# A change to a kernel

A Trainium2 kernel in raw Bass. Each change is traced through the code before it is run; then its result is given, and at the end why.

## The inputs

From the reference program:

~~~python
D_MODEL = 2048
BATCH = 1
SEQ = 256
DEPTH = 1
N_HEADS = 8
N_KV_HEADS = 2
HEAD_DIM = 128
ATTN_WIDTH = N_HEADS * HEAD_DIM
KV_WIDTH = N_KV_HEADS * HEAD_DIM
ROPE_THETA = 500000.0
ROPE_FRACTION = 4
IDX_HEADS = 16
IDX_DIM = 64
TOPK_MAX = 256
Q_BLOCK = 128
POOL_GROUPS = 4
POOL_WINDOWS = (2, 4, 8, 16)
POOL_WIDTH = D_MODEL - ATTN_WIDTH
POOL_GROUP_DIM = POOL_WIDTH // POOL_GROUPS
MIX_WIDTH = ATTN_WIDTH + POOL_WIDTH
N_EXPERT_GROUPS = 4
EXPERTS_PER_GROUP = 8
N_EXPERTS = N_EXPERT_GROUPS * EXPERTS_PER_GROUP
EXPERT_TOPK = 2
D_EXPERT = 512
NORM_EPS = 1e-6
PROJ_SPLITS = (ATTN_WIDTH, KV_WIDTH, KV_WIDTH, IDX_HEADS * IDX_DIM, IDX_DIM, IDX_HEADS, POOL_WIDTH)
PROJ_WIDTH = sum(PROJ_SPLITS)
DEPTH_2 = 2
BLOCK = 128
LRU_WIDTH = 1024
LRU_BLOCKS = 8
LRU_BLOCK_DIM = LRU_WIDTH // LRU_BLOCKS
CONV_WIDTH = 4
LRU_C = 8.0
SWA_Q_HEADS = 16
SWA_KV_HEADS = 2
SWA_HEAD_DIM = 64
SWA_GROUP = SWA_Q_HEADS // SWA_KV_HEADS
SWA_WIDTH = SWA_Q_HEADS * SWA_HEAD_DIM
WINDOW = 128
def setup_inputs(seed=0):
    out = dict(first_inputs(seed))
    for name, value in second_inputs(seed + 1).items():
        if name != "x":
            out[name + "_2"] = value
    return out
def setup_inputs(seed=0):
    import zlib
    import numpy as np
    out = dict(_drawn_inputs(seed))
    spreads = {}
    factors = {'norm1_g': 5.511,
     'q_norm_g': 8.0,
     'k_norm_g': 8.0,
     'pool_scale': 5.719,
     'norm2_g': 3.677,
     'l0_gate_x_b_2': 64.0,
     'l0_gate_a_b_2': 64.0,
     'l0_sinks_2': 7.796,
     'l1_q_norm_2': 8.0,
     'l1_kv_norm_2': 8.0,
     'l1_lambda_q1_2': 21.667,
     'l1_lambda_q2_2': 17.362,
     'l1_subln_2': 36.375,
     'l0_conv_b_2': 3.555}
    for name, (base, spread) in spreads.items():
        noise = np.random.default_rng([zlib.crc32(name.encode()), seed]).standard_normal(out[name].shape)
        drawn = base * np.exp(spread * noise) if base else spread * noise
        out[name] = __import__('jax').numpy.asarray(drawn.astype(out[name].dtype))
    for name, factor in factors.items():
        out[name] = (out[name] * factor).astype(out[name].dtype)
    return out
~~~

## The kernel

This version passes the check below. Parts that the changes do not touch are left out, as marked.

~~~python
from contextlib import ExitStack
import numpy as np
import concourse.bass as bass
from concourse import mybir
ALU = mybir.AluOpType
ACT = mybir.ActivationFunctionType
AX = mybir.AxisListType
F32 = mybir.dt.float32
F32R = mybir.dt.float32r
I32 = mybir.dt.int32
P = 128
D = 2048
S = 256
NT = S // P
KD = D // P
EPS = 1e-6
UNIT = 2048
HALF = UNIT // 2
LAND = (9, 7)
PARTS = 4
SLOTS = 12
NEG = -1.0e38
TAKEN = -3.0e38
N_EXPERTS, N_GROUPS, PER_GROUP, DE = 32, 4, 8, 512
CAP = 32
MAX_TILES = 2 * S // CAP + N_EXPERTS - 1
LAMBDA_INIT = 0.8 - 0.6 * float(np.exp(-0.3))
LRU_C = 8.0
POOL_WINDOWS = (2, 4, 8, 16)
COLS = {}
def _cols():
    at = 0
    for name, n in (("c", 16), ("b_ada", 96), ("norm1_g", 16), ("q_norm_g", 1), ("k_norm_g", 1),
                    ("pool_scale", 8), ("norm2_g", 16), ("gain0", 16), ("gain1", 16), ("gain_f", 16),
                    ("conv_w", 32), ("conv_b", 8), ("gx_b", 8), ("ga_b", 8), ("lam", 8),
                    ("q_norm", 6), ("kv_norm", 4), ("subln", 1), ("sinks", 16), ("dl", 256)):
        COLS[name] = (at, n)
        at += n
    return at
NCOLS = _cols()
CONST = {}
def _const_cols():
    at = 0
    for name, n in (("ident", 128), ("tri", 128), ("rot1", 128), ("rot2", 128), ("rot3", 128),
                    ("cos1", 256), ("sin1", 256), ("cos2", 256), ("sin2", 256), ("cos3", 256),
                    ("sin3", 256), ("causal", 512), ("band", 256), ("icount", 64), ("slot", 128),
                    ("group", 4), ("rev", 8), ("tile", 48), ("cap", 8)):
        CONST[name] = (at, n)
        at += n
    return at
NCONST = _const_cols()
def constants():
    t = np.zeros((P, NCONST), np.float32)
    def put(name, a):
        lo, n = CONST[name]
        t[:, lo:lo + n] = np.asarray(a, np.float32).reshape(P, n)
# ... lines 57 to 62 left out
        rot = np.zeros((P, P))
# ... lines 64 to 85 left out
    put("slot", np.broadcast_to(np.tile(np.arange(CAP), P // CAP)[None], (P, P)))
# ... lines 87 to 91 left out
class Order:
# ... lines 93 to 105 left out
        self.lagged = []
        self.ahead = []
    def add(self, engine, *step):
        assert step not in self.at[engine], step
        self.steps[engine].append(step)
        self.at[engine][step] = len(self.steps[engine])
    def piece(self, key, h, floats, engine, *step):
        if h == 0:
            self.units.append(key)
        self.pieces_of.setdefault(key, []).append(len(self.pieces))
        self.pieces.append((self.units.index(key), h * floats, floats))
        self.freed_by.append((engine, step))
    def will_split_mix(self, name):
        self.ahead += [((name, n), h) for h in range(2) for n in range(2)]
        self.will_split([(name, n) for n in range(2, KD)])
    def will_split(self, keys):
        self.ahead += [(key, h) for key in keys for h in range(2)]
    def load(self, n=1):
        for key, h in self.ahead[:n]:
            q = len(self.halves)
            self.halves.append(len(self.pieces))
            self.halves_of.setdefault(key, []).append(q)
            self.piece(key, h, 6 * P if key[0] == "uq" else HALF, "dve", "lo", q)
            self.add("act", "hi", q)
            self.add("dve", "lo", q)
        del self.ahead[:n]
    def tick(self):
        now, self.lagged = self.lagged, []
        for n, what, x in now:
            if n > 1:
                self.lagged.append((n - 1, what, x))
            else:
                what(x)
    def drain(self):
        while self.lagged:
            self.tick()
    def mix_head(self, name, *groups):
        for n in range(2):
            self.add("pe", "part", (name, n), 0)
            self.last_use[self.halves_of[name, n][0]] = ("part", (name, n), 0)
            self.load()
            self.tick()
        self.drain()
        self.split_mix(name, *groups)
        self.misc.append(("ssum", name))
    def proj(self, x, halves=None, post=None, loads=1, between=None, first=0):
        if halves is None:
            keys = [(*x, 0), (*x, 1)] if x[0] in PAIRS else [x]
            halves = [q for key in keys for q in self.halves_of[key]]
        for i, q in enumerate(halves):
            if i < first:
                continue
            step = ("proj", x) if i == len(halves) - 1 else ("part", x, i)
            self.add("pe", *step)
            self.last_use[q] = step
            if i < len(halves) - 1:
                self.load()
                if between:
                    between()
        self.acc.append(("proj", x))
        self.add("act", "evac", x)
        if x[0] == "wi":
            self.add("pe", "wiT")
            self.misc.append(("wiT",))
            self.add("dve", "wi")
        if post == "res":
            self.add("dve", "res", x)
            self.add("act", "sq", x)
        self.load(loads)
        if between:
            between()
        self.tick()
        if post == "nr":
            self.lagged.append((1, self.norm_head, x))
            self.lagged.append((2, self.norm_tail, x))
            self.lagged.append((3, self.rotate, x))
        if post == "r":
            self.lagged.append((1, self.rotate, x))
        if post == "res":
            self.lagged.append((2, self.sum_squares, x))
    def sum_squares(self, x):
        self.add("pe", "ss", x)
    def norm_input(self, name):
        self.add("dve", "ssum", name)
        self.add("act", "sqrtn", name)
        self.add("dve", "rstd", name)
        self.add("dve", "scaled", name, 0)
        for g in range(4):
            if g < 3:
                self.add("dve", "scaled", name, g + 1)
            for c in range(4 * g, 4 * g + 4):
                self.add("act", "hh", name, c)
                self.add("dve", "hl", name, c)
    def split_mix(self, name, *groups):
        for c in groups:
            self.add("act", "mh", name, c)
            self.add("dve", "ml", name, c)
    def norm_head(self, x):
        self.add("pe", "nrm", x)
        self.misc.append(("nrm", x))
        self.add("dve", "nrm", x)
    def norm_tail(self, x):
        self.add("act", "sqrt", x)
        self.add("dve", "qn", x)
    def rotate(self, x):
        self.add("pe", "rot", x)
        (self.early if x[0] in ("k", "ki", "qi", "q") else self.misc).append(("rot", x))
        self.add("dve", "rot", x)
    def job(self, j):
        self.add("pe", "S", j)
        self.add("dve", "soft", j)
        self.lagged.append((1, self.exponents, j))
        self.lagged.append((2, self.scale, j))
        self.lagged.append((3, self.turn, j))
        self.lagged.append((4, self.values, j))
    def exponents(self, j):
        self.add("act", "exp", j)
    def scale(self, j):
        self.add("dve", "scale", j)
    def turn(self, j):
        self.add("pe", "T", j)
        self.add("act", "pt", j)
    def values(self, j):
        self.add("pe", "O", j)
        self.add("dve", "out", j)
ADA_RATE = 0.85
PAIRS = ("v", "bv", "dv")
def order_a():
# ... lines 234 to 237 left out
    def ada_t(b):
        o.add("pe", "adaT", b)
        o.add("dve", "adaT", b)
    def ada(b, q):
        if q == 1 and ("adaT", b - 1) not in o.at["pe"] and b:
            ada_t(b - 1)
        for h in range(2):
            o.piece(("ada", b, q), h, HALF, "pe", "ada", b, q)
        o.add("pe", "ada", b, q)
        if q == 3:
            o.add("act", "evac", ("ada", b))
# ... lines 249 to 272 left out
    for c in range(KD + 1):
# ... lines 274 to 276 left out
        if c:
            o.add("dve", "hl", "x", c - 1)
    o.load(2)
    left = [(b, q) for b in range(8, 24) for q in range(4)]
    owed = [0.0]
    def between():
        owed[0] += ADA_RATE
        while owed[0] >= 1 and left:
            owed[0] -= 1
            b, q = left.pop(0)
            ada(b, q)
    idx = [(qt, c) for qt in range(2) for c in range(8)]
    for x, post in rest:
        o.proj(x, post=post, between=between)
        if x[0] == "q":
            for _ in range(2):
                i = idx.pop(0)
                o.add("pe", "idx", i)
                o.acc.append(("idx", i))
                o.add("act", "evac", ("idx", i))
                o.add("dve", "idx", i)
    while len(left) % 4:
        ada(*left.pop(0))
    done = 24 - len(left) // 4
    ada_t(done - 1)
    o.add("dve", "topk", 0)
    o.proj(("p", 0))
    o.proj(("p", 1))
    o.tick()
    o.job(0)
    o.proj(("p", 2))
    o.add("dve", "pool", 0)
    o.add("dve", "topk", 1)
    o.proj(("p", 3))
    o.job(1)
    o.add("dve", "pool", 1)
    o.proj(("p", 4))
    o.proj(("p", 5))
    o.job(2)
    o.proj(("p", 6))
    o.add("dve", "pool", 2)
    o.tick()
    o.proj(("p", 7))
    o.job(3)
    o.add("dve", "pool", 3)
    o.tick()
    o.tick()
    for g in range(4):
        for dc in range(2):
            o.add("pe", "pmm", (g, dc))
            o.acc.append(("pmm", (g, dc)))
            o.add("act", "evac", ("pmm", (g, dc)))
    o.split_mix("wo", 2, 3, 0)
    o.mix_head("wo", 1)
    for n in range(KD):
        o.proj(("wo", n), post="res", between=between, first=int(n < 2))
    while left:
        ada(*left.pop(0))
    ada_t(23)
    o.add("dve", "cols")
    o.drain()
    o.add("dve", "ssum", "wo")
    o.add("act", "sqrtn", "wo")
    o.add("dve", "rstd", "wo")
    o.acc.append(("router",))
    for c in range(KD):
# ... lines 343 to 348 left out
    for tt in range(NT):
        for q in range(4):
            o.add("pe", "h2t", (tt, q))
            o.acc.append(("h2t", (tt, q)))
            o.add("act", "evac", ("h2t", (tt, q)))
    o.add("dve", "top1")
    o.add("act", "pexp")
# ... lines 356 to 360 left out
def order_bc():
# ... lines 362 to 365 left out
    o.will_split(ahead)
    o.will_split_mix("wb")
    ahead = [("cq", n) for n in range(6)] + [("ckv", n) for n in range(4)] + [("kr", 0)]
    ahead += [(name, n) for name in ("dk", "dq") for n in range(8)]
    ahead += [("dv", n, h) for n in range(4) for h in range(2)]
    ahead += [(name, n) for name in ("dg", "mg") for n in range(8)]
    ahead += [("uq", 4), ("uq", 5), ("uq", 0), ("uq", 1), ("ukv", 0), ("ukv", 1)]
    ahead += [("uq", 2), ("uq", 3)]
    o.will_split(ahead)
    o.ahead += [(("ukv", n), h) for h in range(2) for n in (2, 3)]
    o.will_split_mix("wc")
    o.misc.append(("ssum", "moe"))
    for n in range(KD):
        o.add("dve", "res", ("moe", n))
        o.add("act", "sq", ("moe", n))
        o.add("pe", "ss", ("moe", n))
    o.load(PARTS)
    o.norm_input("moe")
    for n in range(2):
        o.proj(("bk", n))
    o.proj(("bv", 0))
    for n in range(8):
        o.proj(("bq", n))
    jobs = [("b", g, hh, qt) for g in range(2) for hh in range(2) for qt in range(2)]
    def lru_gates(p):
        for n in (2 * p, 2 * p + 1):
            o.add("pe", "lgate", n)
            if n % 2:
                o.acc.append(("lgate", n))
            o.add("act", "evac", ("lgate", n))
            o.add("dve", "lruA", n)
    def lru_decay(p):
        o.add("act", "lruB", p)
        o.add("dve", "lruC", p)
    def lru_scan(p):
        o.add("act", "lruD", p)
        for n in (2 * p, 2 * p + 1):
            o.add("dve", "lruE", n)
# ... lines 404 to 452 left out
    def dkz(p):
        o.add("dve", "dkz", p)
    def dnorm_squares(p):
        o.add("act", "dsq", p)
    def dnorm_sums(p):
        o.add("pe", "dn", p)
        o.misc.append(("dn", p))
        o.add("dve", "dn", p)
    def dnorm_apply(p):
        o.add("act", "dsqrt", p)
        o.add("dve", "dfin", p)
# ... lines 464 to 478 left out
    def q_up(u):
        for h, c in enumerate((2 * u, 2 * u + 1)):
            o.proj(("qn", c) if c < 8 else ("qr", c - 8), halves=[o.halves_of["uq", u][h]],
                   post=None if c < 8 else "r")
    def kv_up(u):
        for c in (2 * u, 2 * u + 1):
            o.proj(("kn", c), halves=[o.halves_of["ukv", u][0]], loads=c % 2)
        o.proj(("vm", u), halves=[o.halves_of["ukv", u][1]])
# ... lines 487 to 517 left out
A = order_a()
BC = order_bc()
def program(nc, t):
    with ExitStack() as ctx:
        def sb(name, shape, dt=F32):
            return ctx.enter_context(nc.sbuf_tensor(name, shape, dt))
        def sem(name):
            return ctx.enter_context(nc.semaphore(name))
        X = sb("X", [P, KD, S])
        low = sb("low", [P, 48, S])
        cst = sb("cst", [P, NCONST])
        col = sb("col", [P, NCOLS])
        SB = sb("SB", [P, 2, 4, S])
        PTS = sb("PTS", [P, NT, 4, P])
        ones = sb("ones", [P, P])
# ... lines 533 to 540 left out
        def inside(name, shape, dt, kib):
            return nc.alloc_sbuf_tensor_at(name, shape, dt, offset=arena_at + 1024 * kib)
        WH = inside("WH", [P, PARTS, HALF], F32R, 0)
        WL = inside("WL", [P, PARTS, HALF], F32R, 4 * PARTS)
        HH = inside("HH", [P, KD, S], F32R, 8 * PARTS)
        HL = inside("HL", [P, KD, S], F32R, 8 * PARTS + KD)
# ... lines 547 to 550 left out
        def W(a, n=1):
            if a >= 68:
                return high_a[:, a - 68:a - 68 + n, :]
            if a >= 48:
                return high_bc[:, a - 48:a - 48 + n, :]
            assert a + n <= 48
            return low[:, a:a + n, :]
        def K(name, lo=0, n=None):
            at, size = CONST[name]
            return cst[:, at + lo:at + lo + (size - lo if n is None else n)]
        def C(name, lo=0, n=None):
            at, size = COLS[name]
            return col[:, at + lo:at + lo + (size - lo if n is None else n)]
        acc = [ctx.enter_context(nc.psum_tensor(f"acc{i}", [P, 512], F32)) for i in range(2)]
        psS = ctx.enter_context(nc.psum_tensor("psS", [P, 4, S], F32))
        psT = ctx.enter_context(nc.psum_tensor("psT", [P, NT, 4, P], F32))
        psO = ctx.enter_context(nc.psum_tensor("psO", [P, 4, P], F32))
        psM = ctx.enter_context(nc.psum_tensor("psM", [P, 512], F32))
# ... lines 569 to 576 left out
        act_link, dve_link = sem("act_link"), sem("dve_link")
        tile_in = [sem(f"tile_in{i}") for i in range(SLOTS)]
        moe = {n: sem(n) for n in ("pick_ready", "g_full", "g_copied", "gt_full", "xg_ready", "w_used",
                                   "h_copied", "ht_full", "hs_ready", "silu_done", "at_ready", "oe_ready",
                                   "sct_full", "sct_copied", "scj_ready", "scw_ready", "y_full", "y_added",
                                   "j_ready", "pick_half", "weigh_half", "h3_ready")}
        out_done = sem("out_done")
        MIX = 0
        aQ, aK, aV, aQI, aKI, aAD, aKR, aWR, aRT, aT2 = 16, 24, 26, 28, 36, 38, 40, 41, 44, 45
        aPR, aSC, aWK, aRL, aPS, aTM, aSQ, aHT, aWI, aPW, aCB = 28, 46, 68, 70, 70, 70, 74, 76, 76, 16, 78
        mYT, mH2, mGS, mXG, mHS, mOE, mST, mSJ, mSW = 0, 16, 32, 34, 36, 40, 42, 43, 47
        bK, bV, bQ, bGW, bY, bLX, bGI, bGR, bLA, bTH = 16, 20, 22, 30, 38, 46, 48, 50, 52, 54
        cQN, cKN, cVM, cCQ, cCKV, cKR, cDZ, cQR, cOR, cDS = 16, 24, 32, 40, 46, 50, 52, 52, (56, 64), 66
        cDQ, cDK = 16, 24
        dRT, dT2, dTM, dSQ, dHT, dKX = 58, 59, 60, 62, 64, 66
        V_a = W(aV, 2).rearrange("p k (g d) -> p k g d", d=P)
        V_b = W(bV, 2).rearrange("p k (g d) -> p k g d", d=P)
        V_c = W(cVM, 8).rearrange("p a s -> p (a s)").rearrange("p (k h d) -> p k h d", k=NT, d=P)
        PW = W(aPW, 8).rearrange("p a s -> p (a s)").rearrange("p (g k d) -> p g k d", g=4, k=2)
        GW = W(bGW, 8).rearrange("p a s -> p (a s)").rearrange("p (w n d) -> p w n d", w=2, n=8)
        WR = W(aWR, 3).rearrange("p a s -> p (a s)")[:, 0:KD * 36].rearrange("p (k n) -> p k n", n=36)
        AD = W(aAD, 2).rearrange("p a s -> p (a s)")
        cB = W(aCB, 2).rearrange("p a s -> p (a s)").rearrange("p (k m) -> p k m", m=CAP)
        S1, S2 = 0, 1
        cs, g1, g2, sub = small[:, 0:16], small[:, 16:32], small[:, 32:48], small[:, 48:49]
# ... lines 602 to 609 left out
        SG = scr[:, 0:64].rearrange("p (t c) -> p t c", t=NT)
        SG2 = scr[:, 64:128].rearrange("p (t c) -> p t c", t=NT)
        J = scr[:, 128:256]
        SWA_ = scr[:, 256:512].rearrange("p (t c) -> p t c", t=NT)
        H1T = scr[:, 512:640].rearrange("p (c m) -> p c m", m=CAP)
        H3T = scr[:, 640:768].rearrange("p (c m) -> p c m", m=CAP)
        AT = scr[:, 768:896].rearrange("p (c m) -> p c m", m=CAP)
        SL1 = scr[:, 896:1024].rearrange("p (c m) -> p c m", m=CAP)
        ident = K("ident")
        def jobs_of(o):
            return [s[1] for s in o.steps["pe"] if s[0] == "S"]
        def keys_of(j):
            return P * ((j[-1] if isinstance(j, tuple) else j // 2) + 1)
        def qt_of(j):
            return j[-1] if isinstance(j, tuple) else j // 2
        def rot_of(x):
            return {"k": "rot1", "q": "rot1", "ki": "rot2", "qi": "rot2"}.get(x[0], "rot3")
        def rot_chunk(x):
            at = {"k": aK, "q": aQ, "ki": aKR, "qi": aQI, "kr": dKX, "qr": cQR}[x[0]]
            return W(at + x[1])[:, 0, :]
        def scaled_at(c):
            return 60 + c % 8
        def pooled(g):
            return W(aPR + 2 * g, 2)
        rt = W(68, 12).rearrange("p a s -> p (a s)")
        RTS = W(aKR).rearrange("p a s -> p (a s)")
        LG = rt[:, 0:72].rearrange("p (t n) -> p t n", t=NT)
# ... lines 637 to 641 left out
        MM = rt[:, 448:512].rearrange("p (t n) -> p t n", t=NT)
# ... lines 643 to 649 left out
        def M_of(tt):
            return MM[:, tt, :]
        block = ctx.enter_context(nc.Block())
        @block.sync
        def _(sp):
# ... lines 655 to 674 left out
            stream(0, A, t["stream_a"])
            sp.wait_ge(done[0]["pe"], A.at["pe"][("proj", ("wo", KD - 1))])
            for s in range(SLOTS):
                sp.dma_start(ring[:, s, :], (t["w1"], t["w3"], t["w2"])[s // 4][0, s % 4, :, :]).then_inc(tile_in[s], 16)
# ... lines 679 to 696 left out
        def _(pe):
            def needs(k, engine, o, *step):
                pe.wait_ge(done[k][engine], o.at[engine][step])
            def landed(k, o, p):
                pe.wait_ge(unit_in[k][p % LAND[k]], 16 * (p // LAND[k] + 1))
                return land[k][:, p % LAND[k], :]
            def attention(k, o, kind, j, jobs):
                n = jobs.index(j)
                qt, nk = qt_of(j), keys_of(j)
                q = slice(P * qt, P * qt + P)
                if kind == "S":
                    if n:
                        needs(k, "dve", o, "soft", jobs[n - 1])
                    if k == 0:
                        g = j % 2
                        for h in range(4):
                            mm = pe.matmul(psS[:, h, 0:nk], W(aQ + 4 * g + h)[:, 0, q], W(aK + g)[:, 0, 0:nk],
                                           start=True, stop=True)
                    elif j[0] == "b":
                        _, g, hh, _ = j
                        for c in range(2):
                            mm = pe.matmul(psS[:, 2 * c:2 * c + 2, 0:nk], W(bQ + 4 * g + 2 * hh + c)[:, 0, q],
                                           W(bK + 2 * g, 2)[:, :, 0:nk], start=True, stop=True)
                    elif j[0] == "d":
                        needs(k, "dve", o, "dkz", j[1])
                        for c in range(2):
                            mm = pe.matmul(psS[:, 2 * c:2 * c + 2, 0:nk], W(cDQ + 2 * j[1] + c)[:, 0, q],
                                           W(cDZ + 2 * c, 2)[:, :, 0:nk], start=True, stop=True)
                    else:
                        needs(k, "act", o, "evac", ("kn", 4 * j[1] + 3))
                        needs(k, "dve", o, "rot", ("qr", 3))
                        for c in range(4):
                            h = 4 * j[1] + c
                            pe.matmul(psS[:, c, 0:nk], W(cQN + h)[:, 0, q], W(cKN + h)[:, 0, 0:nk],
                                      start=True, stop=False)
                            mm = pe.matmul(psS[:, c, 0:nk], W(cQR + h // 2)[:, 0, q],
                                           W(cKR + h % 2)[:, 0, 0:nk], start=False, stop=True)
                if kind == "T":
                    if k == 0 and n == 0:
# ... lines 736 to 760 left out
            def product(k, o, x, i, bank):
# ... lines 762 to 773 left out
                else:
                    q, rows, cols, wide = o.halves_of[x][i], range(8 * i, 8 * i + 8), slice(0, HALF), False
                    if name in ("wo", "wb", "wc"):
                        rows = range(8 - 8 * i, 16 - 8 * i)
                    last = i == 1
                needs(k, "dve", o, "lo", q)
                wh, wl = (z[:, q % PARTS, cols].rearrange("p (k m) -> p k m", k=len(rows)) for z in (WH, WL))
                terms = [(a, b, c, kk) for kk in range(len(rows)) for a, b, c in ((wh, HH, 0), (wl, HH, 1), (wh, HL, 2))]
                normed = {("k", 0): "x", ("bk", 0): "moe", ("cq", 0): "wb"}.get(x)
                for tt in range(NT if wide else 1):
                    for z, (w, h, term, kk) in enumerate(terms):
                        if normed and term == 0:
                            needs(k, "dve", o, "hl", normed, rows[kk])
                        if x in (("qr", 0), ("kn", 0)) and term == 0:
                            needs(k, "dve", o, "cl", *(("cq", kk) if name == "qr" else ("ckv", kk)))
                        if x in (("wo", 0), ("wb", 0), ("wc", 0)) and term == 0 and kk % 4 == 0:
                            needs(k, "dve", o, "ml", name, rows[kk] // 4)
                        stop = last and z == len(terms) - 1
                        if wide:
                            mm = pe.matmul(bank[:, S * tt:S * tt + S], h[:, rows[kk], P * tt:P * tt + P], w[:, kk, :],
                                           start=(z == 0 and i == 0 and tt == 0), stop=stop, skip_group_check=True)
                        else:
                            mm = pe.matmul(bank[:, 0:S], w[:, kk, :], h[:, rows[kk], :], start=(z == 0 and i == 0), stop=stop)
                mm.then_inc(done[k]["pe"], 1)
            READ = {"wiT": "wi", "routeT": "top1", "ssx": "ssx", "nrm": "nrm", "rot": "rot", "cum": "place", "ssum": "ssum", "dn": "dn"}
            FIRST_SS = {("wo", 0): "wo", ("moe", 0): "moe", ("wb", 0): "wb", ("cq", 0): "cq", ("ckv", 0): "ckv",
                        ("wc", 0): "wc"}
            LAST = {"cq": 5, "ckv": 3}
            def run(k, o):
                jobs = jobs_of(o)
                nr = [s[1] for s in o.steps["pe"] if s[0] == "nrm"]
                def bank_of(step):
                    n = o.acc.index(step)
                    if n >= 2:
                        prev = o.acc[n - 2]
                        needs(k, "act", o, "evac", prev[1] if prev[0] == "proj" else prev)
                    return acc[n % 2]
                def misc_free(item):
                    n = o.misc.index(item)
                    if n:
                        prev = o.misc[n - 1]
                        needs(k, "dve", o, READ[prev[0]], *prev[1:])
                for step in o.steps["pe"]:
# ... lines 817 to 820 left out
                    if what in ("proj", "part"):
                        x = step[1]
                        i = step[2] if what == "part" else {"v": 3, "bv": 3, "dv": 3, "qn": 0, "qr": 0, "kn": 0, "vm": 0}.get(x[0], 1)
                        product(k, o, x, i, bank_of(("proj", x)))
                        continue
# ... lines 826 to 838 left out
                    elif what == "adaT":
                        needs(k, "act", o, "evac", ("ada", step[1]))
                        if step[1]:
                            needs(k, "dve", o, "adaT", step[1] - 1)
# ... lines 843 to 846 left out
                    elif what == "wiT":
                        misc_free(step)
                        needs(k, "act", o, "evac", ("wi", 0))
                        for tt in range(NT):
                            mm = pe.transpose(psM[:, P * tt:P * tt + P], W(aWI)[:, 0, P * tt:P * tt + P], ident)
                    elif what == "ssx":
                        needs(k, "dve", o, "setup")
                        needs(k, "act", o, "sqx")
                        for c in range(KD):
                            mm = pe.matmul(psM[:, 0:S], ones[:, :], W(MIX + c)[:, 0, :], start=(c == 0), stop=(c == KD - 1))
                    elif what == "ss":
                        x = step[1]
                        if x in FIRST_SS:
                            misc_free(("ssum", x[0]))
                        needs(k, "act", o, "evac" if x[0] in ("cq", "ckv") else "sq", x)
                        sq = aSQ if k == 0 else dSQ
                        mm = pe.matmul(psM[:, 0:S], ones[:, :], W(sq + x[1] % 2)[:, 0, :], start=(x[1] == 0),
                                       stop=(x[1] == LAST.get(x[0], KD - 1)))
                    elif what == "nrm":
                        x = step[1]
                        misc_free(step)
                        needs(k, "act", o, "evac", x)
                        mm = pe.matmul(psM[:, 0:S], ones[:, :], W(aSQ + nr.index(x) % 2)[:, 0, :], start=True, stop=True)
                    elif what == "rot":
                        x = step[1]
                        n = o.early.index(step) if step in o.early else None
                        if n == 0:
# ... lines 874 to 880 left out
                        else:
                            needs(k, "act", o, "evac", x)
                        mm = pe.matmul((psM if n is None else bankT[0])[:, 0:S], K(rot_of(x)), rot_chunk(x), start=True, stop=True)
                    elif what == "idx":
                        qt, c = step[1]
                        if c == 0 and qt == 0:
                            needs(k, "dve", o, "rot", ("qi", 7))
                        bank = bank_of(step)
                        nk = P * (qt + 1)
# ... lines 890 to 955 left out
            GS = W(mGS, 2).rearrange("p a s -> p (a s)")
            XG = W(mXG, 2).rearrange("p a s -> p (a s)").rearrange("p (c n m) -> p c n m", c=4, m=CAP)
            HS = W(mHS, 4).rearrange("p (b a) s -> p b (a s)", b=2)
            OE = W(mOE, 2).rearrange("p a s -> p (a s)")
            SJ = W(mSJ, 4)
            SW = W(mSW).rearrange("p a s -> p (a s)").rearrange("p (t c) -> p t c", t=NT)
            H2 = W(mH2, 16).rearrange("p a s -> p (a s)").rearrange("p (t d) -> p t d", t=NT)
            def gather(i):
                pe.wait_ge(moe["pick_ready"], i + 1)
                for tt in range(NT):
                    for n in range(4):
                        mm = pe.matmul(bG[CAP * n:CAP * n + CAP, :], SG[:, tt, :], H2[:, tt, 512 * n:512 * n + 512],
                                       start=(tt == 0), stop=(tt == NT - 1), tile_position=(0, CAP * n))
                mm.then_inc(moe["g_full"], 1)
            def gather_t(i):
                pe.wait_ge(moe["g_copied"], i + 1)
                for c in range(4):
                    mm = pe.transpose(bGT[:, P * c:P * c + P], GS[:, P * c:P * c + P], ident)
                mm.then_inc(moe["gt_full"], 1)
            def spread(i):
                pe.wait_ge(moe["scw_ready"], i + 1)
                for tt in range(NT):
                    mm = pe.transpose(bG[:, P * tt:P * tt + P], SW[:, tt, :], ident)
                mm.then_inc(moe["sct_full"], 1)
            def scatter(i):
                pe.wait_ge(moe["oe_ready"], i + 1)
                pe.wait_ge(moe["scj_ready"], i + 1)
                for m in range(8):
                    c, half = m // 2, m % 2
                    pe.wait_ge(moe["y_added"], i * 8 + m + 1)
                    pe.matmul(ybank[m % 2], OE[:, P * c:P * c + P], SJ[:, 2 * half:2 * half + 2, :],
                              start=True, stop=True).then_inc(moe["y_full"], 1)
# ... lines 988 to 1022 left out
        def _(act):
            link = [0]
            def then(ins):
                link[0] += 1
                ins.then_inc(act_link, 1)
                act.wait_ge(act_link, link[0])
            def run(k, o):
# ... lines 1030 to 1033 left out
                def needs(engine, *step):
                    act.wait_ge(done[k][engine], o.at[engine][step])
                def evac(x):
                    item = ("proj", x) if ("proj", x) in o.at["pe"] else (*x, 3) if x[0] == "ada" else x
                    bank = None if x[0] == "ada" else psM if item not in o.acc else acc[o.acc.index(item) % 2]
# ... lines 1039 to 1121 left out
                for step in o.steps["act"]:
# ... lines 1123 to 1159 left out
                    elif what == "ch":
                        _, name, c = step
                        if c == 0:
                            needs("pe", "proj", ("mg", 7))
                            needs("dve", "cqn" if name == "cq" else "ckvn")
                        src, at = (cCQ, 0) if name == "cq" else (cCKV, 6)
                        ins = act.activation(HH[:, at + c, :], W(src + c)[:, 0, :], ACT.Copy)
                    elif what == "silu":
# ... lines 1168 to 1180 left out
                        ins = act.activation(W(aRT)[:, 0, :], W(aRT)[:, 0, :], ACT.Sqrt)
                    elif what == "sqrtn":
                        needs("dve", "ssum", step[1])
                        r = W(aRT if k == 0 else dRT)[:, 0, :]
                        ins = act.activation(r, r, ACT.Sqrt)
                    elif what == "sq":
                        x = step[1]
                        n = x[1]
                        needs("dve", "res", x)
                        if n >= 2:
                            needs("pe", "ss", (x[0], n - 2))
                        sq = aSQ if k == 0 else dSQ
                        if n == KD - 2:
                            act.activation(small[:, 201:202], ones[:, 0:1], ACT.Sqrt)
                        ins = act.activation(W(sq + n % 2)[:, 0, :], X[:, n, :], ACT.Square)
                    elif what == "exp":
                        j = step[1]
                        n, nk = jobs.index(j), keys_of(j)
                        needs("dve", "soft", j)
                        st = jst[:, n % 2, :, :]
                        for h in range(4):
                            s = SB[:, n % 2, h, 0:nk]
                            ins = act.activation(s, s, ACT.Exp, bias=st[:, 1, h:h + 1], accum_out=st[:, 2, h:h + 1])
                        if k and j[0] == "b":
# ... lines 1205 to 1250 left out
            GS = W(mGS, 2).rearrange("p a s -> p (a s)")
            XG = W(mXG, 2).rearrange("p a s -> p (a s)")
            HS = W(mHS, 4).rearrange("p (b a) s -> p b (a s)", b=2)
            OE = W(mOE, 2).rearrange("p a s -> p (a s)")
            ST = W(mST).rearrange("p a s -> p (a s)")
            def copy_gather(i, first=False):
                act.wait_ge(moe["g_full"], i + 1)
                if not first:
                    act.wait_ge(moe["gt_full"], i)
                act.activation(GS, acc[0][:, :], ACT.Copy).then_inc(moe["g_copied"], 1)
            def copy_inputs(i):
                act.wait_ge(moe["gt_full"], i + 1)
                act.activation(XG, acc[1][:, :], ACT.Copy).then_inc(moe["xg_ready"], 1)
# ... lines 1264 to 1284 left out
        def _(dve):
            link = [0]
            def then(ins):
                link[0] += 1
                ins.then_inc(dve_link, 1)
                dve.wait_ge(dve_link, link[0])
            def shifted_add(out, a, d):
                dve.tensor_copy(out[:, :, 0:d], a[:, :, 0:d])
                then(dve.tensor_tensor(out[:, :, d:S], a[:, :, d:S], a[:, :, 0:S - d], ALU.add))
            def first_max(x, m, key, one, n, lead):
                then(dve.tensor_tensor(key, x, m[:, :, None].to_broadcast([P, NT, n]), ALU.is_equal))
                then(dve.tensor_tensor(key, key, lead[:, None, :].to_broadcast([P, NT, n]), ALU.mult))
                then(dve.tensor_reduce(r1[:, 7, :], key, AX.X, ALU.max))
                then(dve.tensor_tensor(one, key, r1[:, 7, :][:, :, None].to_broadcast([P, NT, n]), ALU.is_equal))
            def run(k, o):
# ... lines 1300 to 1302 left out
                RT = W(aRT if k == 0 else dRT)[:, 0, :]
                T2 = W(aT2 if k == 0 else dT2)[:, 0, :]
                def needs(engine, *step):
                    dve.wait_ge(done[k][engine], o.at[engine][step])
# ... lines 1307 to 1352 left out
                def attention_out(j):
                    n, qt = jobs.index(j), qt_of(j)
                    q = slice(P * qt, P * qt + P)
                    needs("pe", "O", j)
                    if k == 0:
                        return dve.tensor_copy(W(MIX + 4 * (j % 2), 4)[:, :, q], psO[:, :, :])
                    if j[0] == "b":
                        for half in range(2):
                            r = slice(64 * half, 64 * half + 64)
                            mix = W(MIX + 8 + 4 * j[1] + 2 * j[2], 2)[r, :, q]
                            ins = dve.tensor_tensor(mix, psO[r, half:4:2, :], mix, ALU.mult)
                        return ins
                    if j[0] == "d":
                        return dve.tensor_copy(W(cOR[j[1] % 2], 2)[:, :, q], psO[:, 0:2, :])
                    mix = W(MIX + 4 * j[1], 4)[:, :, q]
                    return dve.tensor_tensor(mix, psO[:, :, :], mix, ALU.mult)
                def rms(n, width):
                    return dve.tensor_scalar(RT, psM[:, 0:S], 1.0 / width, EPS, ALU.mult, ALU.add)
                for step in o.steps["dve"]:
# ... lines 1372 to 1473 left out
                    elif what == "topk":
# ... lines 1475 to 1478 left out
                        for r in range(8):
                            m8 = top[:, 8 * (r % 2):8 * (r % 2) + 8]
                            then(dve.max(m8, wk))
                            then(dve.match_replace(wk, m8, wk, TAKEN))
                        mb = W(aSC + qt)[:, 0, 0:nk]
                        then(dve.tensor_scalar(mb, wk, 2 * NEG, NEG, ALU.is_gt, ALU.mult))
                        ins = dve.tensor_tensor(mb, mb, causal, ALU.add)
                    elif what == "pool":
                        g = step[1]
                        win = POOL_WINDOWS[g]
                        p = W(aPR + 2 * g, 2)
                        needs("act", "evac", ("p", 2 * g + 1))
                        a, b = W(aPS, 2), W(aPS + 2, 2)
                        shifted_add(a, p, 1)
                        d = 2
# ... lines 1494 to 1500 left out
                        ins = dve.tensor_tensor(p, b, p, ALU.subtract)
                    elif what == "soft":
                        ins = softmax_head(step[1])
                    elif what == "scale":
                        ins = softmax_tail(step[1])
                    elif what == "out":
                        ins = attention_out(step[1])
                    elif what == "res":
                        name, n = step[1]
                        if name == "moe":
                            ins = dve.scalar_tensor_tensor(out=X[:, n, :], in0=W(mYT + n)[:, 0, :], scalar=gt2[:, n:n + 1],
                                                           in1=X[:, n, :], op0=ALU.mult, op1=ALU.add)
                        else:
                            needs("act", "evac", step[1])
                            tm = W((aTM if k == 0 else dTM) + n % 2)[:, 0, :]
                            ins = dve.tensor_tensor(X[:, n, :], X[:, n, :], tm, ALU.add)
                    elif what == "ssum":
                        name = step[1]
                        width = {"cq": 768, "ckv": 512}.get(name, D)
                        needs("pe", "ss", (name, width // P - 1))
                        ins = rms(0, width)
                    elif what == "rstd":
                        needs("act", "sqrtn", step[1])
                        if step[1] == "moe":
                            dve.memset(W(bK, 4), 0.0)
                        if step[1] == "wb":
                            dve.memset(W(cDZ, 4), 0.0)
                            dve.memset(W(cKR, 2), 0.0)
                        ins = dve.reciprocal(RT, RT)
                    elif what == "h":
                        _, name, c = step
                        if c >= 2:
                            needs("act", "hh", name, c - 2)
                        ins = dve.tensor_scalar(W(aHT + c % 2)[:, 0, :], W(MIX + c)[:, 0, :], g1[:, c:c + 1], sh1[:, c:c + 1],
                                                ALU.mult, ALU.add)
                    elif what in ("h2", "final"):
                        g = g2 if what == "h2" else C("gain_f")
# ... lines 1538 to 1540 left out
                    elif what in ("cqn", "ckvn"):
                        name = what[:-1]
                        needs("act", "sqrtn", name)
                        then(dve.reciprocal(RT, RT))
                        g, at, n = (C("q_norm"), cCQ, 6) if name == "cq" else (C("kv_norm"), cCKV, 4)
                        for c in range(n):
                            z = W(at + c)[:, 0, :]
                            ins = dve.scalar_tensor_tensor(out=z, in0=z, scalar=g[:, c:c + 1], in1=RT,
                                                           op0=ALU.mult, op1=ALU.mult)
                    elif what == "top1":
                        needs("pe", "routeT")
                        then(dve.tensor_copy(rt[:, 0:72], psM[:, 0:72]))
                        gl = LG[:, :, 0:4]
                        then(dve.tensor_reduce(r1[:, 0, :], gl, AX.X, ALU.max))
# ... lines 1555 to 1701 left out
            OE = W(mOE, 2).rearrange("p a s -> p (a s)")
            ST = W(mST).rearrange("p a s -> p (a s)")
            SJ = W(mSJ, 4)
            SW = W(mSW).rearrange("p a s -> p (a s)").rearrange("p (t c) -> p t c", t=NT)
            YT = W(mYT, 16)
# ... lines 1707 to 1716 left out
            def pick(i, first=False):
                dve.wait_ge(moe["j_ready"], i + 1)
                if not first:
                    dve.wait_ge(moe["g_full"], i)
                for tt in range(NT):
                    dve.tensor_scalar(SG2[:, tt, :], J[:, 0:CAP], slot(0, tt), None, ALU.is_equal)
                    ins = dve.tensor_scalar(SG[:, tt, :], J[:, 0:CAP], slot(1, tt), None, ALU.is_equal)
                ins.then_inc(moe["pick_half"], 1)
                dve.wait_ge(moe["pick_half"], i + 1)
                dve.tensor_tensor(SG, SG, SG2, ALU.add).then_inc(moe["pick_ready"], 1)
            def weigh(i, first=False):
                if not first:
                    dve.wait_ge(moe["sct_full"], i)
                for tt in range(NT):
                    dve.tensor_scalar(SWA_[:, tt, :], J, slot(0, tt), weight(0, tt), ALU.is_equal, ALU.mult)
                    ins = dve.tensor_scalar(SW[:, tt, :], J, slot(1, tt), weight(1, tt), ALU.is_equal, ALU.mult)
                ins.then_inc(moe["weigh_half"], 1)
                dve.wait_ge(moe["weigh_half"], i + 1)
                dve.tensor_tensor(SW, SW, SWA_, ALU.add).then_inc(moe["scw_ready"], 1)
                dve.wait_ge(moe["scw_ready"], i + 1)
                dve.tensor_scalar(J, J, float(CAP), None, ALU.add).then_inc(moe["j_ready"], 1)
            def add_out(m, i):
                c, half = m // 2, m % 2
                y = YT[:, 8 * half + c:8 * half + c + 5:4, :]
                src = [psM, acc[1]][m % 2][:, :].rearrange("p (a s) -> p a s", a=2)
                dve.wait_ge(moe["y_full"], i * 8 + m + 1)
                dve.tensor_tensor(y, src, y, ALU.add).then_inc(moe["y_added"], 1)
# ... lines 1744 to 1771 left out
def _unit(w):
    k, n = w.shape
    return w.reshape(k // P, P, n).transpose(1, 0, 2).reshape(P, -1)
def _stream(order, part):
    out = np.zeros((len(order.units), P, UNIT), np.float32)
    for u, key in enumerate(order.units):
        a = part(key)
        out[u, :, 0:a.shape[1]] = a
    return out
def kernel(**inputs):
# ... lines 1782 to 1792 left out
    def twice(w):
        return np.concatenate([w, w], axis=1)
    def part_a(key):
# ... lines 1796 to 1803 left out
        if name == "wi":
            return _unit(np.tile(w_in[:, off["wi"]:off["wi"] + 16], (1, 8)))
# ... lines 1806 to 1832 left out
    def column(v):
        return v.reshape(-1, P).T
    def rows(v):
        return np.broadcast_to(v.reshape(1, -1), (P, v.size))
# ... lines 1837 to 1862 left out
    t = {k: nc.dram_tensor(f"in_{k}", v.shape, F32, kind="ExternalInput").ap() for k, v in arrays.items()}
    t["out"] = nc.dram_tensor("out_0", (P, KD, S), F32, kind="ExternalOutput").ap()
# ... lines 1865 to 1868 left out
~~~

## The check

Each version is built for the chip and then run in the instruction-level simulator with its race detector on. The run must end, and the outputs must be finite and agree with the reference within bounds. A version can fail by a data race, a semaphore race, a deadlock, NaN or inf, wrong values, a read of memory that it has not written, or a refusal by the build. The simulator fills memory that was never written with NaN and refuses most reads of bytes that still belong to an earlier tile.

## Change 1, to the kernel above

~~~diff
--- before.py
+++ after.py
@@ -182,7 +182,12 @@
         if post == "r":
             self.lagged.append((1, self.rotate, x))
         if post == "res":
-            self.lagged.append((2, self.sum_squares, x))
+            self.lagged.append((1, self.add_squares, x))
+    def add_squares(self, x):
+        if x[1]:
+            self.add("dve", "sqsum", x)
+        if x[1] == KD - 1:
+            self.sum_squares(x)
     def sum_squares(self, x):
         self.add("pe", "ss", x)
     def norm_input(self, name):
@@ -302,15 +307,14 @@
     o.add("dve", "topk", 0)
     o.proj(("p", 0))
     o.proj(("p", 1))
-    o.tick()
     o.job(0)
     o.proj(("p", 2))
     o.add("dve", "pool", 0)
-    o.add("dve", "topk", 1)
     o.proj(("p", 3))
     o.job(1)
     o.add("dve", "pool", 1)
     o.proj(("p", 4))
+    o.add("dve", "topk", 1)
     o.proj(("p", 5))
     o.job(2)
     o.proj(("p", 6))
@@ -374,13 +378,15 @@
     o.will_split(ahead)
     o.ahead += [(("ukv", n), h) for h in range(2) for n in (2, 3)]
     o.will_split_mix("wc")
+    o.load(1)
     o.misc.append(("ssum", "moe"))
     for n in range(KD):
         o.add("dve", "res", ("moe", n))
         o.add("act", "sq", ("moe", n))
         o.add("pe", "ss", ("moe", n))
-    o.load(PARTS)
+    o.load(1)
     o.norm_input("moe")
+    o.load(2)
     for n in range(2):
         o.proj(("bk", n))
     o.proj(("bv", 0))
@@ -583,12 +589,12 @@
         out_done = sem("out_done")
         MIX = 0
         aQ, aK, aV, aQI, aKI, aAD, aKR, aWR, aRT, aT2 = 16, 24, 26, 28, 36, 38, 40, 41, 44, 45
-        aPR, aSC, aWK, aRL, aPS, aTM, aSQ, aHT, aWI, aPW, aCB = 28, 46, 68, 70, 70, 70, 74, 76, 76, 16, 78
+        aPR, aSC, aWK, aRL, aPS, aTM, aSQ, aHT, aWI, aPW, aCB, aSA = 28, 46, 68, 70, 70, 70, 74, 76, 76, 16, 78, 77
         mYT, mH2, mGS, mXG, mHS, mOE, mST, mSJ, mSW = 0, 16, 32, 34, 36, 40, 42, 43, 47
         bK, bV, bQ, bGW, bY, bLX, bGI, bGR, bLA, bTH = 16, 20, 22, 30, 38, 46, 48, 50, 52, 54
         cQN, cKN, cVM, cCQ, cCKV, cKR, cDZ, cQR, cOR, cDS = 16, 24, 32, 40, 46, 50, 52, 52, (56, 64), 66
         cDQ, cDK = 16, 24
-        dRT, dT2, dTM, dSQ, dHT, dKX = 58, 59, 60, 62, 64, 66
+        dRT, dT2, dTM, dSQ, dSA, dKX = 58, 59, 60, 62, 64, 66
         V_a = W(aV, 2).rearrange("p k (g d) -> p k g d", d=P)
         V_b = W(bV, 2).rearrange("p k (g d) -> p k g d", d=P)
         V_c = W(cVM, 8).rearrange("p a s -> p (a s)").rearrange("p (k h d) -> p k h d", k=NT, d=P)
@@ -709,6 +715,7 @@
                         needs(k, "dve", o, "soft", jobs[n - 1])
                     if k == 0:
                         g = j % 2
+                        needs(k, "dve", o, "rot", ("q", 4 * g + 3))
                         for h in range(4):
                             mm = pe.matmul(psS[:, h, 0:nk], W(aQ + 4 * g + h)[:, 0, q], W(aK + g)[:, 0, 0:nk],
                                            start=True, stop=True)
@@ -796,8 +803,7 @@
                             mm = pe.matmul(bank[:, 0:S], w[:, kk, :], h[:, rows[kk], :], start=(z == 0 and i == 0), stop=stop)
                 mm.then_inc(done[k]["pe"], 1)
             READ = {"wiT": "wi", "routeT": "top1", "ssx": "ssx", "nrm": "nrm", "rot": "rot", "cum": "place", "ssum": "ssum", "dn": "dn"}
-            FIRST_SS = {("wo", 0): "wo", ("moe", 0): "moe", ("wb", 0): "wb", ("cq", 0): "cq", ("ckv", 0): "ckv",
-                        ("wc", 0): "wc"}
+            FIRST_SS = (("wo", KD - 1), ("moe", 0), ("wb", KD - 1), ("cq", 0), ("ckv", 0), ("wc", KD - 1))
             LAST = {"cq": 5, "ckv": 3}
             def run(k, o):
                 jobs = jobs_of(o)
@@ -858,10 +864,13 @@
                         x = step[1]
                         if x in FIRST_SS:
                             misc_free(("ssum", x[0]))
-                        needs(k, "act", o, "evac" if x[0] in ("cq", "ckv") else "sq", x)
-                        sq = aSQ if k == 0 else dSQ
-                        mm = pe.matmul(psM[:, 0:S], ones[:, :], W(sq + x[1] % 2)[:, 0, :], start=(x[1] == 0),
-                                       stop=(x[1] == LAST.get(x[0], KD - 1)))
+                        sq = W((aSQ if k == 0 else dSQ) + x[1] % 2)[:, 0, :]
+                        if x[0] in ("wo", "wb", "wc"):
+                            needs(k, "dve", o, "sqsum", x)
+                            sq = W(aSA if k == 0 else dSA)[:, 0, :]
+                        else:
+                            needs(k, "act", o, "sq" if x[0] == "moe" else "evac", x)
+                        mm = pe.matmul(psM[:, 0:S], ones[:, :], sq, start=(x in FIRST_SS), stop=(x[1] == LAST.get(x[0], KD - 1)))
                     elif what == "nrm":
                         x = step[1]
                         misc_free(step)
@@ -1187,12 +1196,17 @@
                         x = step[1]
                         n = x[1]
                         needs("dve", "res", x)
-                        if n >= 2:
-                            needs("pe", "ss", (x[0], n - 2))
-                        sq = aSQ if k == 0 else dSQ
+                        sq = W((aSQ if k == 0 else dSQ) + n % 2)[:, 0, :]
+                        if x[0] == "moe":
+                            if n >= 2:
+                                needs("pe", "ss", (x[0], n - 2))
+                        elif n == 0:
+                            sq = W(aSA if k == 0 else dSA)[:, 0, :]
+                        elif n >= 3:
+                            needs("dve", "sqsum", (x[0], n - 2))
                         if n == KD - 2:
                             act.activation(small[:, 201:202], ones[:, 0:1], ACT.Sqrt)
-                        ins = act.activation(W(sq + n % 2)[:, 0, :], X[:, n, :], ACT.Square)
+                        ins = act.activation(sq, X[:, n, :], ACT.Square)
                     elif what == "exp":
                         j = step[1]
                         n, nk = jobs.index(j), keys_of(j)
@@ -1507,6 +1521,11 @@
                         ins = attention_out(step[1])
                     elif what == "res":
                         name, n = step[1]
+                        if step[1] == ("moe", 0):
+                            dve.memset(W(bK, 4), 0.0)
+                        if step[1] == ("wb", 0):
+                            dve.memset(W(cDZ, 4), 0.0)
+                            dve.memset(W(cKR, 2), 0.0)
                         if name == "moe":
                             ins = dve.scalar_tensor_tensor(out=X[:, n, :], in0=W(mYT + n)[:, 0, :], scalar=gt2[:, n:n + 1],
                                                            in1=X[:, n, :], op0=ALU.mult, op1=ALU.add)
@@ -1514,6 +1533,11 @@
                             needs("act", "evac", step[1])
                             tm = W((aTM if k == 0 else dTM) + n % 2)[:, 0, :]
                             ins = dve.tensor_tensor(X[:, n, :], X[:, n, :], tm, ALU.add)
+                    elif what == "sqsum":
+                        x = step[1]
+                        needs("act", "sq", x)
+                        total = W(aSA if k == 0 else dSA)[:, 0, :]
+                        ins = dve.tensor_tensor(total, total, W((aSQ if k == 0 else dSQ) + x[1] % 2)[:, 0, :], ALU.add)
                     elif what == "ssum":
                         name = step[1]
                         width = {"cq": 768, "ckv": 512}.get(name, D)
@@ -1521,11 +1545,6 @@
                         ins = rms(0, width)
                     elif what == "rstd":
                         needs("act", "sqrtn", step[1])
-                        if step[1] == "moe":
-                            dve.memset(W(bK, 4), 0.0)
-                        if step[1] == "wb":
-                            dve.memset(W(cDZ, 4), 0.0)
-                            dve.memset(W(cKR, 2), 0.0)
                         ins = dve.reciprocal(RT, RT)
                     elif what == "h":
                         _, name, c = step
~~~

### Trace

1. Hunks in order.
 - `proj`: the "res" lag falls from 2 to 1 and calls `add_squares`, which adds the DVE step "sqsum" and a single PE "ss" at n=15.
 - `order_a`: one `o.tick()` before `job(0)` goes, and `topk 1` moves from after p2 to after p4.
 - `order_bc`: `load(PARTS)` becomes 1 before the moe loop, 1 after it and 2 after `norm_input`.
 - Chunk names: `aSA`=77 is new; `dSA`=64 replaces `dHT`.
 - `S`: a new wait on DVE rot of `("q", 4g+3)`.
 - `FIRST_SS`, "ss": for wo, wb and wc, one matmul over SA into psM.
 - ACT "sq": n=0 writes SA; n>=3 waits for sqsum n-2.
 - DVE "res": takes over the memsets of bK, cDZ and cKR from "rstd".
 - DVE "sqsum": total += SQ[n%2].

2. Do the ss flags hold? For wo, `("wo", 15)` is in `FIRST_SS`, so start is true, and `LAST.get(..., 15)` makes stop true. One matmul fills psM[:, 0:256]. For moe, start is at 0 and stop at 15. cq starts at 0 and stops at 5; ckv stops at 3. `misc_free` moves to the first real write of psM. ssum waits on `("ss", (name, 15))`, which still exists. These agree.

3. SQ slots. sq 0 writes SA; sq 1 writes SQ[1]; sq 2 writes SQ[0], which no sqsum reads earlier, since sqsum starts at 1. sq 3 writes SQ[1] and waits for sqsum 1, its reader. sq 15 waits for sqsum 13. Could that deadlock? Emission is res n, sq n, loads, then the tick with sqsum n-1. So sqsum n-2 stands before res n on DVE and needs only sq n-2. No cycle.

4. SA bytes. Chunk 77 was the second aHT chunk; "h" belongs to the x norm, long before wo. Chunk 64 is also `scaled_at(4)` and the first chunk of `cOR[1]`. The wb scaled step comes after ssum, which waits for PE's ss read. For wc, sq 0 follows res 0, evac and proj (wc,0), which waits for every "ml" of the mix. Any use of dHT in left-out lines is not visible.

5. Moved memsets. bK covers 16..19, inside mH2 16..31. Before res (moe,0), DVE has run its last `add_out`, which waits for y_full from PE's last scatter, after all gathers in PE order. cDZ 52..55 and cKR 50..51 overlap bGR, bLA and bTH. Their memsets stand ahead of res (wb,0)'s own wait for evac, but behind DVE's lruE steps, which come after ACT's lruD. Each memset precedes the step's incrementing instruction, so consumers of the later rstd still come after it.

6. Early hi/lo 0. ACT's hi 0 may now run before the moe squares. It writes WH part 0 in the arena. Whether the expert ring overlaps that, and what hi waits on, lies in left-out lines; no finding. The total is still four halves before `("bk", 0)`, so PE's lo waits can be met.

7. Removed tick. If q 7 is last in `rest` (that line is left out), its rotation moves into p2's tick, after S 0. S 0 now waits for rot q 3 and S 1 for rot q 7; p2's tick is emitted before job 1. Jobs 0 and 2 use g=0, jobs 1 and 3 use g=1, so the added line closes the reads of aQ.

8. Moved topk 1. Its last instruction writes `mb` = W(47), the mask for job 2 (qt=1). Formerly soft 1 came after topk 1, and S 2 waits for soft 1, so soft 2 was ordered behind topk 1 through PE. Now soft 1 precedes topk 1, so S 2's wait no longer covers it. Between topk 1 and soft 2 DVE has p5's lo steps, scale 1 and out 0; none visibly waits on something that waited for topk 1. `softmax_head` is left out and may wait itself, so this remains open.

9. Is the running sum on DVE ordered? The step is `needs("act", "sq", x)` then `dve.tensor_tensor(total, total, ...)`. sqsum n reads and writes what sqsum n-1 wrote. The Trainium skill's VectorE page says that issue order and the DRAIN do not make a same-engine read-after-write safe, and that a semaphore is the remedy; it also measured one intervening DVE op removing the stale read on silicon. The kernel's own `then` waits after each dependent instruction.

10. First and middle trips: sqsum 2 needs sq 2, which needs only res 2, and res 2 precedes sqsum 1. But proj 3 emits ACT sq 3 (waits for sqsum 1), hi b, and DVE res 3, lo b, sqsum 2. lo b waits for hi b, which ACT reaches only after sq 3's wait. So sqsum 1 is complete by then. While loads remain, each trip closes through lo b.

11. Last trips. Loads run four halves ahead, so wo and wc, each the end of its ahead list as far as printed, have none left in proj 14 and 15. DVE then has: sqsum 12, res 14, sqsum 13, res 15, sqsum 14, and at the drain sqsum 15. In wo, adaT and cols stand before sqsum 15; in wc nothing printed does. sqsum 15 waits for sq 15, which waited for res 15 and sqsum 13. Neither covers sqsum 14. Likewise sqsum 13 waits for sq 13, which covers sqsum 11 but not 12. evac 14 comes after sq 13 on ACT and adds nothing about sqsum 12.

12. Could a line close this? The end of DVE's step loop is left out. A wait there on the step's own increment would order every pair. The printed steps show none: `ins` is left for an increment, and dependent instructions inside steps use `then`.

13. Weighing. Flags, chunks, memsets and the new S wait hold. The accumulation into `total` at the tails of wo and wc has no printed wait between consecutive read-modify-writes, and it is met on every schedule; the mask of topk 1 lost its route through soft 1 and may be met earlier still. Both would be reported as a data race on DVE's own memory. The forecast is a data race, with real doubt because the step loop's end and `softmax_head` are unseen.

Verdict before the run: it fails with a data race (chance of passing: 42 in 100).

### Result

The version passed the check.

## Why change 1 passed

A near version failed with a data race:

~~~text
RaceCondition: Single-core race (core 0)
READ(low) without proper synchronization with prior op WRITE(low) which is DVE instruction #305, but this READ is only synchronized with DVE instructions through #301.
Prior Instruction I-16095 : DVE TensorTensor out=[dt.float32@low_set+5888:[[12288, 128], [1, 256]]] in=[dt.float32@low_set+5888:[[12288, 128], [1, 256]], dt.float32@cst_set+640:[[3204, 128], [1, 256]]] op=AluOpType.mult  update:S[dve_link]++1
[cut]
~~~

From that version to this one:

~~~diff
--- before.py
+++ after.py
@@ -716,4 +716,5 @@
                     if k == 0:
                         g = j % 2
+                        needs(k, "dve", o, "rot", ("q", 4 * g + 3))
                         for h in range(4):
                             mm = pe.matmul(psS[:, h, 0:nk], W(aQ + 4 * g + h)[:, 0, q], W(aK + g)[:, 0, 0:nk],
~~~

The easiest place to break was the removed `o.tick()` before `o.job(0)`. A "q" projection is rotated at lag 3. If `("q", 7)` ends `rest` (that line is not printed), the ticks of p0, p1 and p2 bring its norm head, norm tail and rotation, so the rotation lands on DVE behind `("soft", 0)`. `S` for job 1 waits only for `soft` of job 0 and reads `W(aQ + 4 * g + h)`, that is chunks 20 to 23. In the earlier kernel the extra tick put the rotation ahead of `soft` of job 0, so that wait covered it.

The near version's message fits. Offset 5888 / 256 is chunk 23, `aQ + 7`; `cst` column 640 is `cos1`, so instruction #305 is a rotation multiply. The reader was synchronised only through #301. The reader is cut; likely it is `S` of job 1.

The single differing line, `needs(k, "dve", o, "rot", ("q", 4 * g + 3))`, makes job 1 wait for `rot` of q 7. The p2 tick that adds it comes before `o.job(1)`, so the wait can be met. The deciding rule, that a cross-engine read needs a wait reaching its producer, comes from the message; the Trainium skill's overview says the same, that engines synchronise only through semaphores.

The trace in hindsight. Step 13 went wrong; steps 11 and 12 hold as far as the lines are printed, and step 12 left the end of the step loop open. Step 7 had found and closed the place the near version fails, but the forecast rested on "no printed wait between consecutive read-modify-writes" of `total`. A step's bare `ins` was taken to mean that the next DVE step is unordered behind it.

The printed code weakens that inference. `norm_input` adds `("rstd", name)` and then `("scaled", name, 0)` with no step between; "rstd" ends in a bare `ins = dve.reciprocal(RT, RT)`, and the scaled step by its name consumes that result (its body is not printed). The passing kernel thus already seems to hold the same adjacency, so the bare `ins` could not count as a certain fault. "Met on every schedule" was therefore unfounded. The run reported nothing at `sqsum`, nor at the mask of `topk` 1 in step 8; what orders either is not printed, and the pass settles neither for the chip.

Step 10 also used `lo` waiting for `hi` as fact, although that wait is not printed.

To carry over. When a change removes a scheduling tick, recount each lagged step's new place in its engine's order and check that every reader on another engine waits for that step itself or for one that still comes after it, not for one it only used to precede.
